# A change to a kernel

A Trainium2 kernel in raw Bass for eight cores. Each change is traced through the code before it is run; then its result is given, and at the end why.

## The reference

~~~python
import jax, jax.numpy as jnp
from jax import lax
import numpy as np
D_MODEL = 1024
BATCH = 8
SEQ = 4096
DEPTH = 2
N_EVEN = (DEPTH + 1) // 2
N_ODD = DEPTH // 2
EPS = 1e-6
A_WIDTH = D_MODEL // 2
CONV_WIDTH = 3
B_WIDTH = D_MODEL // 2
HG_HEADS = 4
HG_DK = B_WIDTH // HG_HEADS
HG_DV = B_WIDTH // HG_HEADS
HG_CHUNK = 64
IN0_SIZES = (A_WIDTH, A_WIDTH, A_WIDTH, B_WIDTH, B_WIDTH, B_WIDTH, B_WIDTH)
IN0_COLS = sum(IN0_SIZES)
IN0_SPLITS = tuple(int(s) for s in np.cumsum(IN0_SIZES)[:-1])
GM_WIDTH = D_MODEL
GM_GROUPS = 4
GM_CHUNK = 128
D_FF = 4 * D_MODEL
kernel_name = "hybrid_conv_hgrn2_gmlp_adaln"
def rmsnorm(x, g):
    xf = x.astype(jnp.float32)
    inv = lax.rsqrt(jnp.mean(xf * xf, axis=-1, keepdims=True) + EPS)
    return (xf * inv).astype(x.dtype) * g
def layernorm(x, g, b):
    xf = x.astype(jnp.float32)
    mu = jnp.mean(xf, axis=-1, keepdims=True)
    xc = xf - mu
    inv = lax.rsqrt(jnp.mean(xc * xc, axis=-1, keepdims=True) + EPS)
    return (xc * inv).astype(x.dtype) * g + b
def ada_modulation(c, w, b):
    m = jnp.einsum('bd,de->be', jax.nn.silu(c), w) + b
    return jnp.split(m[:, None, :], 6, axis=-1)
def short_conv_mixer(gate_b, gate_c, h, w_conv, b_conv):
    z = gate_c * h
    s = z.shape[1]
    zp = jnp.pad(z, ((0, 0), (CONV_WIDTH - 1, 0), (0, 0)))
    conv = b_conv
    for tap in range(CONV_WIDTH):
        conv = conv + zp[:, tap:tap + s, :] * w_conv[tap]
    return gate_b * conv
def hgrn2_mixer(q, f_logit, i, g, lower_bound, gain):
    f32 = jnp.float32
    bsz, s, _ = q.shape
    n_chunks = s // HG_CHUNK
    lb = lower_bound.astype(f32)
    f = lb + (1.0 - lb) * jax.nn.sigmoid(f_logit.astype(f32))
    log_f = jnp.log(f)
    k = 1.0 - f
    def to_chunks(t, d):
        return t.reshape(bsz, n_chunks, HG_CHUNK, HG_HEADS, d).transpose(1, 0, 3, 2, 4)
    qc = to_chunks(q.astype(f32), HG_DK)
    kc = to_chunks(k, HG_DK)
    lfc = to_chunks(log_f, HG_DK)
    vc = to_chunks(i.astype(f32), HG_DV)
    causal = jnp.tril(jnp.ones((HG_CHUNK, HG_CHUNK), dtype=bool))[:, :, None]
    def step(state, inp):
        qb, kb, lfb, vb = inp
        cum = jnp.cumsum(lfb, axis=2)
        o_inter = jnp.einsum('bhck,bhkv->bhcv', qb * jnp.exp(cum), state)
        diff = cum[:, :, :, None, :] - cum[:, :, None, :, :]
        decay = jnp.exp(jnp.where(causal, diff, -jnp.inf))
        scores = jnp.einsum('bhtk,bhtsk,bhsk->bhts', qb, decay, kb)
        o_intra = jnp.einsum('bhts,bhsv->bhtv', scores, vb)
        last = cum[:, :, -1:, :]
        k_dec = kb * jnp.exp(last - cum)
        new_state = (jnp.exp(last[:, :, 0, :])[..., None] * state
                     + jnp.einsum('bhck,bhcv->bhkv', k_dec, vb))
        return new_state, o_inter + o_intra
    s0 = jnp.zeros((bsz, HG_HEADS, HG_DK, HG_DV), f32)
    _, o = lax.scan(step, s0, (qc, kc, lfc, vc))
    o = o.transpose(1, 0, 3, 2, 4).reshape(bsz, s, HG_HEADS, HG_DV)
    o = o * lax.rsqrt(jnp.mean(o * o, axis=-1, keepdims=True) + EPS)
    o = o.reshape(bsz, s, HG_HEADS * HG_DV) * gain.astype(f32) * jax.nn.silu(g.astype(f32))
    return o.astype(q.dtype)
def spatial_gating_mixer(z, ln_g, ln_b, w_s, b_s):
    u, v = jnp.split(z, 2, axis=-1)
    v = layernorm(v, ln_g, ln_b)
    bsz, s, e = v.shape
    vc = v.reshape(bsz, s // GM_CHUNK, GM_CHUNK, GM_GROUPS, e // GM_GROUPS)
    mask = jnp.tril(jnp.ones((GM_CHUNK, GM_CHUNK), dtype=w_s.dtype))
    w = w_s * mask
    mixed = jnp.einsum('gts,bnsgd->bntgd', w, vc) + b_s.T[None, None, :, :, None]
    return u * mixed.reshape(bsz, s, e)
def setup_inputs(seed: int = 0) -> dict:
    key = jax.random.key(seed)
    ks = jax.random.split(key, 24)
    nrm = jax.random.normal
    D = D_MODEL
    inp = {}
    inp["x"] = nrm(ks[0], (BATCH, SEQ, D), jnp.float32)
    inp["c"] = nrm(ks[1], (BATCH, D), jnp.float32)
    inp["ada_w"] = nrm(ks[2], (DEPTH, D, 6 * D), jnp.float32) * D ** -0.5
    inp["ada_b"] = nrm(ks[3], (DEPTH, 6 * D), jnp.float32) * 0.02
    inp["norm_mix_g"] = 1.0 + 0.02 * nrm(ks[4], (DEPTH, D), jnp.float32)
    inp["norm_ffn_g"] = 1.0 + 0.02 * nrm(ks[5], (DEPTH, D), jnp.float32)
    inp["w_in0"] = nrm(ks[6], (N_EVEN, D, IN0_COLS), jnp.float32) * D ** -0.5
    inp["conv_w"] = nrm(ks[7], (N_EVEN, CONV_WIDTH, A_WIDTH), jnp.float32) * CONV_WIDTH ** -0.5
    inp["conv_b"] = 0.02 * nrm(ks[8], (N_EVEN, A_WIDTH), jnp.float32)
    inp["hg_lb"] = 0.5 * nrm(ks[9], (DEPTH + 1, B_WIDTH), jnp.float32)
    inp["hg_gain"] = 1.0 + 0.02 * nrm(ks[10], (N_EVEN, B_WIDTH), jnp.float32)
    inp["w_out0"] = nrm(ks[11], (N_EVEN, A_WIDTH + B_WIDTH, D), jnp.float32) * (A_WIDTH + B_WIDTH) ** -0.5
    inp["w_in1"] = nrm(ks[12], (N_ODD, D, 2 * GM_WIDTH), jnp.float32) * D ** -0.5
    inp["b_in1"] = 0.02 * nrm(ks[13], (N_ODD, 2 * GM_WIDTH), jnp.float32)
    inp["gm_ln_g"] = 1.0 + 0.02 * nrm(ks[14], (N_ODD, GM_WIDTH), jnp.float32)
    inp["gm_ln_b"] = 0.02 * nrm(ks[15], (N_ODD, GM_WIDTH), jnp.float32)
    inp["gm_ws"] = nrm(ks[16], (N_ODD, GM_GROUPS, GM_CHUNK, GM_CHUNK), jnp.float32) * GM_CHUNK ** -0.5
    inp["gm_bs"] = 1.0 + 0.02 * nrm(ks[17], (N_ODD, GM_GROUPS, GM_CHUNK), jnp.float32)
    inp["w_out1"] = nrm(ks[18], (N_ODD, GM_WIDTH, D), jnp.float32) * GM_WIDTH ** -0.5
    inp["w_ff1"] = nrm(ks[19], (DEPTH, D, D_FF), jnp.float32) * D ** -0.5
    inp["w_ff2"] = nrm(ks[20], (DEPTH, D_FF, D), jnp.float32) * D_FF ** -0.5
    inp["final_g"] = 1.0 + 0.02 * nrm(ks[21], (D,), jnp.float32)
    return inp
def reference(x, c, ada_w, ada_b, norm_mix_g, norm_ffn_g, w_in0, conv_w, conv_b,
              hg_lb, hg_gain, w_out0, w_in1, b_in1, gm_ln_g, gm_ln_b, gm_ws, gm_bs,
              w_out1, w_ff1, w_ff2, final_g):
    lower_bounds = jnp.cumsum(jax.nn.softmax(hg_lb.astype(jnp.float32), axis=0), axis=0)
    for layer in range(DEPTH):
        sh1, sc1, g1, sh2, sc2, g2 = ada_modulation(c, ada_w[layer], ada_b[layer])
        h = rmsnorm(x, norm_mix_g[layer]) * (1.0 + sc1) + sh1
        j = layer // 2
        if layer % 2 == 0:
            p = jnp.einsum('bsd,de->bse', h, w_in0[j])
            a_b, a_c, a_h, b_q, b_f, b_i, b_g = jnp.split(p, IN0_SPLITS, axis=-1)
            y_a = short_conv_mixer(a_b, a_c, a_h, conv_w[j], conv_b[j])
            y_b = hgrn2_mixer(b_q, b_f, b_i, b_g, lower_bounds[layer], hg_gain[j])
            y = jnp.einsum('bse,ed->bsd', jnp.concatenate([y_a, y_b], axis=-1), w_out0[j])
        else:
            z = jax.nn.gelu(jnp.einsum('bsd,de->bse', h, w_in1[j]) + b_in1[j])
            y = spatial_gating_mixer(z, gm_ln_g[j], gm_ln_b[j], gm_ws[j], gm_bs[j])
            y = jnp.einsum('bse,ed->bsd', y, w_out1[j])
        x = x + g1 * y
        h = rmsnorm(x, norm_ffn_g[layer]) * (1.0 + sc2) + sh2
        hid = jnp.square(jax.nn.relu(jnp.einsum('bsd,df->bsf', h, w_ff1[layer])))
        x = x + g2 * jnp.einsum('bsf,fd->bsd', hid, w_ff2[layer])
    return rmsnorm(x, final_g)
~~~

## The kernel

This version passes the check below. Parts that the changes do not touch are left out, as marked.

~~~python
import contextlib
import numpy as np
import concourse.bass as bass
import concourse.mybir as mybir
from concourse.bass_utils import run_bass_kernel_spmd
F32 = mybir.dt.float32
BF16 = mybir.dt.bfloat16
AF = mybir.ActivationFunctionType
ALU = mybir.AluOpType
D = 1024
S = 4096
TT = 512
NT = S // TT
# ... lines 14 to 26 left out
V_LNB = 192
# ... lines 28 to 52 left out
class DSem:
    __slots__ = ("h", "count", "last", "i")
    def __init__(self, handle, i):
# ... lines 56 to 58 left out
        self.last = None
# ... lines 60 to 64 left out
class Prog:
# ... lines 66 to 77 left out
    def dsem(self):
        n = len(self.dsems)
        if n == len(self.handles):
            self.handles.append(self.stack.enter_context(self.nc.semaphore("d%d" % n)))
        d = DSem(self.handles[n], n)
        self.dsems.append(d)
        return d
    def bank(self):
# ... lines 86 to 91 left out
        self.banks.append(b)
        return b
    def buf(self, name, lo, size):
        b = Buf(name, lo, lo + size)
        for o in self.ranged:
            if o.lo < b.hi and b.lo < o.hi:
                b.over.append(o)
                o.over.append(b)
        self.ranged.append(b)
        return b
    def op(self, q, fn, reads=(), writes=(), cost=0.1, dsem=None, table=None, nbytes=0, after=()):
# ... lines 103 to 105 left out
        preds = set(a.i for a in after if a is not None)
        for b in reads:
            assert b.w is not None or b.lo < 0, b.name
            if b.w is not None:
                preds.add(b.w)
            for x in b.over:
                if x.w is not None:
                    preds.add(x.w)
        for b in writes:
            if b.w is not None:
                preds.add(b.w)
            preds.update(b.r)
            for x in b.over:
                if x.w is not None:
                    preds.add(x.w)
                preds.update(x.r)
        if dsem is not None:
            if dsem.last is not None:
                preds.add(dsem.last)
            dsem.last = o.i
# ... lines 126 to 133 left out
        for b in reads:
            if b.w != o.i:
                b.r.append(o.i)
# ... lines 137 to 142 left out
        o.take = []
        o.holds = set(b.hold for b in list(reads) + list(writes) if b.hold is not None)
        for n in sorted(o.holds):
            if not self.banks[n].users:
                o.take.append(n)
            self.banks[n].users.append(o.i)
        for p in o.preds:
            self.ops[p].succs.append(o.i)
        self.ops.append(o)
# ... lines 152 to 154 left out
    def schedule(self):
# ... lines 156 to 168 left out
        for o in ops:
            if o.npred == 0:
                future[o.q].append((0.0, o.key, o.i))
        left = len(ops)
        while left:
            best = None
            for q in ENGINES:
                if avail[q]:
                    t = free[q]
                elif future[q]:
# ... lines 179 to 209 left out
            if q == "act" and o.table is not None and o.table != table:
                table = o.table
                order[q].append(("table", table))
# ... lines 213 to 222 left out
            for n in o.holds:
                busers[n] -= 1
                b = where[n]
                blast[b].append(o.i)
# ... lines 227 to 229 left out
            order[q].append(("op", o))
            glob.append(o)
            left -= 1
            for s_ in o.succs:
                x = ops[s_]
                x.npred -= 1
                if x.npred == 0:
# ... lines 237 to 242 left out
                    future[x.q].append((r, x.key, x.i))
# ... lines 244 to 246 left out
    def place_waits(self, glob, order):
# ... lines 248 to 252 left out
        for n, o in enumerate(glob):
# ... lines 254 to 256 left out
            for p in sorted(o.preds, key=lambda p: -pos[p]):
# ... lines 258 to 263 left out
                w.append((s, v))
# ... lines 265 to 278 left out
        for q in ENGINES:
            lst = []
            for kind, x in order[q]:
                if kind == "table":
                    lst.append(("t", x))
# ... lines 284 to 287 left out
                for s, v in best.items():
                    lst.append(("w", self.handle(s), v))
                if x.dsem is None:
                    lst.append(("o", x.fn, self.sem[q], 1))
                else:
                    lst.append(("o", x.fn, x.dsem.h, 16))
            self.q[q] = lst
        for q in ENGINES:
            if count[q]:
                self.q["sp"].append(("w", self.sem[q], count[q]))
        for d in self.dsems:
            if d.count:
                self.q["sp"].append(("w", d.h, d.count))
    def handle(self, s):
        return self.sem[s[1]] if s[0] == "q" else self.dsems[s[1]].h
    def emit(self, qn, eng):
        for th in self.q[qn]:
            if th[0] == "w":
                eng.wait_ge(th[1], th[2])
            elif th[0] == "t":
# ... lines 308 to 310 left out
SLOT = 8192
AR = 51680 * 4
KB = 1024
def build_program(ntiles=NT):
# ... lines 315 to 330 left out
    with contextlib.ExitStack() as stack:
# ... lines 332 to 345 left out
        ps = stack.enter_context(nc.psum_tensor("ps", [128, 8, 512], F32))
# ... lines 347 to 350 left out
        def record(P):
# ... lines 352 to 355 left out
            b_consts, b_vcol, b_small, b_sil, b_lb = Buf("consts"), Buf("vcol"), Buf("small"), Buf("sil"), Buf("lb")
            b_mod = [[Buf("mod%d_%d" % (l, g)) for g in range(6)] for l in range(2)]
            b_s1 = [[Buf("s1_%d_%d" % (l, w)) for w in range(2)] for l in range(2)]
            xsb = [[Buf("xs%d_%d" % (t, c)) for c in range(8)] for t in range(NT)]
            def view(off, shape, dtype):
# ... lines 361 to 371 left out
                elif len(shape) == 4:
                    v = v.rearrange("p (a b c) -> p a b c", b=shape[2], c=shape[3])
                return v, sz
            class Region:
                def __init__(self, start, end=AR):
                    self.o = int(start)
                    self.end = int(end)
                def take(self, name, shape, dtype, nbuf=1):
                    v, sz = view(self.o, shape, dtype)
                    sz = (sz + 31) // 32 * 32
                    per = sz // nbuf
                    bufs = [P.buf("%s%d" % (name, i), self.o + i * per, per) for i in range(nbuf)]
                    self.o += sz
                    assert self.o <= self.end, (name, self.o, self.end)
                    return v, bufs
# ... lines 387 to 396 left out
            def stt(out, in0, scalar, in1, op0, op1, reads, writes, cost=0.75):
                return P.op("dve", lambda e: e.scalar_tensor_tensor(out=out, in0=in0, scalar=scalar, in1=in1, op0=op0,
                                                                    op1=op1), reads, writes, cost)
# ... lines 400 to 405 left out
            def dma(q, out, in_, reads, writes, ds, nbytes, after=()):
                return P.op(q, lambda e: e.dma_start(out=out, in_=in_), reads, writes, 0.4, dsem=ds, nbytes=nbytes,
                            after=after)
# ... lines 409 to 412 left out
            def group8(bk, lhs, rhs, reads, n=8, start=True, stop=True, cost=1.73):
                pairs = [(lhs(k), rhs(k)) for k in range(n)]
                def f(e):
                    ins = None
                    for k, (a, b) in enumerate(pairs):
                        ins = mm(e, ps[:, bk, :], a, b, start and k == 0, stop and k == n - 1)
# ... lines 419 to 425 left out
            def vc(base, i):
                return vcol[:, base + i:base + i + 1]
            wslot = [P.buf("wslot%d" % k, k * SLOT, SLOT) for k in range(16)]
            wds = [P.dsem() for _ in range(16)]
            wlast = []
            def pool_dma(out, in_, reads, writes, ds, nbytes):
                o = dma("pool", out, in_, reads, writes, ds, nbytes, after=[wlast[-4]] if len(wlast) >= 4 else [])
                wlast.append(o)
# ... lines 434 to 444 left out
            RS = Region(196 * 1024)
# ... lines 446 to 452 left out
            for t in range(2):
                bk = next_main()
                P.op("pe", lambda e, t=t, bk=bk: e.transpose(out=ps[:, bk, 0:128], in_=vrow[:, t, :], identity=ident),
                     [b_vrow, b_consts], [bank[bk]], 0.3)
                P.op("dve", lambda e, t=t, bk=bk: e.tensor_copy(out=vcol[:, t * 128:(t + 1) * 128], in_=ps[:, bk, 0:128]),
                     [bank[bk]], [b_vcol], 0.3)
            act(siluc[:], vcol[:, V_C:V_C + 8], AF.Silu, [b_vcol], [b_sil], 0.25, T_SILU)
            act(etmp[:, 0:12], vcol[:, V_HGLB:V_HGLB + 12], AF.Exp, [b_vcol], [b_lb], 0.25, T_EXP)
            tt(etmp[:, 12:16], etmp[:, 0:4], etmp[:, 4:8], ALU.add, [b_lb], [b_lb], 0.1)
            tt(etmp[:, 12:16], etmp[:, 12:16], etmp[:, 8:12], ALU.add, [b_lb], [b_lb], 0.1)
            P.op("dve", lambda e: e.reciprocal(out=etmp[:, 12:16], in_=etmp[:, 12:16]), [b_lb], [b_lb], 0.1)
            tt(lbc[:, 0:4], etmp[:, 0:4], etmp[:, 12:16], ALU.mult, [b_lb], [b_lb], 0.1)
            ts(lbc[:, 4:8], lbc[:, 0:4], -0.5, 0.5, ALU.mult, ALU.add, [b_lb], [b_lb], 0.1)
            ts(lbc[:, 8:12], lbc[:, 0:4], 0.5, 0.5, ALU.mult, ALU.add, [b_lb], [b_lb], 0.1)
# ... lines 467 to 470 left out
            def ada_piece(l, pc, ap, b, ds):
# ... lines 472 to 474 left out
                def f(e):
                    ins = None
                    for es in range(2):
                        for kc in range(8):
                            ins = mm(e, ps[:, bk, es:es + 1], ap[:, kc, es * 128:(es + 1) * 128], siluc[:, kc:kc + 1],
# ... lines 480 to 484 left out
                tt(modc[:, col:col + 2], ps[:, bk, 0:2], vcol[:, V_ADAB + col:V_ADAB + col + 2], ALU.add,
                   [bank[bk], b_vcol], [b_mod[l][grp]], 0.15)
                if pc % 4 == 3 and grp in (1, 4):
# ... lines 488 to 490 left out
                    stt(s1c[:, o:o + 8], modc[:, l * 48 + grp * 8:l * 48 + grp * 8 + 8], 1.0, vcol[:, base:base + 8],
                        ALU.add, ALU.mult, [b_mod[l][grp], b_vcol], [b_s1[l][w]], 0.15)
            RM = Region(72 * KB, 144 * KB)
# ... lines 494 to 511 left out
            RM = Region(144 * KB, 160 * KB)
# ... lines 513 to 515 left out
            RM = Region(160 * KB, 176 * KB)
            xr, xrb = RM.take("xr", [128, 8, TT], F32, 8)
            RM = Region(176 * KB)
# ... lines 519 to 521 left out
            RM = Region(186.25 * KB)
# ... lines 523 to 533 left out
            xls = [P.dsem() for _ in range(8)]
            xss = [P.dsem() for _ in range(8)]
            nx = {}
            def x_load(ring, src, sbufs, c, t):
# ... lines 538 to 541 left out
                dma("sp", xr[:, s, :], src[c, :, t * TT:(t + 1) * TT], sbufs, [xrb[s]], xls[s], 1 << 18)
# ... lines 543 to 551 left out
            def norm_inv(bk, invB, b_inv):
                act(invB, ps[:, bk, :], AF.Ln, [bank[bk], b_small], [b_inv], 0.7, T_EXP, epsc[:, 0:1])
                act(invB, invB, AF.Exp, [b_inv], [b_inv], 0.6, T_EXP, scale=-0.5)
            def norm_b(l, which, t, src, sb_of, xr, xrb, h, hb, invB, b_inv, tmp, tmpb):
                sh = 0 if which == 0 else 3
                for c in range(8):
                    s = x_load((xr, xrb, 0), src, sb_of(t, c), c, t)
                    tb = c % 2
                    tt(tmp[:, tb, :], xr[:, s, :], invB, ALU.mult, [xrb[s], b_inv], [tmpb[tb]])
# ... lines 561 to 565 left out
            def m0_norm(t):
                p = t % 2
                norm(0, 0, t, x_d, lambda t, c: [], xr, xrb, hTs[p], hTbs[p],
                     invB, b_inv, tmp, tmpb)
            WV, WF, WQ, WG, WC, WH, WB, WO0, WO1 = range(9)
            win = {k: slot_view(k, "k") for k in range(9)}
            def m0_proj(t, slot, j, after=()):
# ... lines 573 to 575 left out
                group8(bk, lambda k: w[:, k, j * 128:(j + 1) * 128], lambda k: hTs[p][:, k, :],
                       [wslot[slot]] + hTbs[p] + list(after))
                return bk
            def m0_v(t, g):
                p = t % 2
                bk = next_main()
                w = win[WV]
                group8(bk, lambda k: hTs[p][:, k, g * 128:(g + 1) * 128], lambda k: w[:, k, :],
                       [wslot[WV]] + hTbs[p])
                act(vts[p][:, g, :], ps[:, bk, :], AF.Copy, [bank[bk]], [vtbs[p][g]])
            def m0_f(t, j):
                s = (j % 2) * 5
                bk = m0_proj(t, WF, j)
                act(G[:, s, :], ps[:, bk, :], AF.Tanh, [bank[bk]], [Gb[s]], table=T_SILU, scale=0.5)
            def m0_g(t, j):
                bk = m0_proj(t, WG, j)
                act(sg[:, j, :], ps[:, bk, :], AF.Silu, [bank[bk]], [sgb[j]], table=T_SILU)
            def c8(ap, t=64):
                return ap.rearrange("p (c t) -> p c t", t=t)
            def m0_gates(t, j):
# ... lines 596 to 604 left out
                ts(a2, a0, -1.0, 1.0, ALU.mult, ALU.add, [b0], [b2])
                P.op("dve", lambda e: e.tensor_tensor_scan(out=a3, data0=cmask, data1=a1, initial=0.0, op0=ALU.mult,
                                                           op1=ALU.add), [b1, b_consts], [b3], 1.22)
# ... lines 608 to 614 left out
                tt(el[:, u, :], c8(a4)[:, :, 31], c8(a4)[:, :, 63], ALU.mult, [b4], [elb[u]], 0.1)
                tt(KO(0), v4(a2), v4(a1), ALU.mult, [b2, b1], [Kb[u]])
                tt(KO(512), v4(a2), v4(a0), ALU.mult, [b2, b0], [Kb[u]])
                tt(KS0, KD0, c8(a4)[:, :, 63:64].to_broadcast([128, 8, 32]), ALU.mult,
                   [Kb[u], b4], [Kb[u]], 0.4)
                bk = m0_proj(t, WQ, j, [b3])
                stt(Q[:, 2 * u, :], ps[:, bk, :], la(j), a4, ALU.mult, ALU.mult, [bank[bk], b4, b_lb], [Qb[2 * u]])
                tt(c8(Q[:, 2 * u + 1, :])[:, :, 0:32], c8(Q[:, 2 * u, :])[:, :, 32:64],
                   c8(a4)[:, :, 31:32].to_broadcast([128, 8, 32]), ALU.mult, [Qb[2 * u], b4], [Qb[2 * u + 1]], 0.4)
            def m0_unit(t, j):
# ... lines 625 to 629 left out
                psT = ps[:, BT, :].bitcast(BF16)
# ... lines 631 to 639 left out
                def fS(e):
                    ins = None
                    for g in range(4):
                        for I in range(2):
                            lhs = Kf[:, u * 1568 + I * 512 + g * 128:u * 1568 + I * 512 + g * 128 + 128]
                            rhs = Q4[:, 0, 2 * g:2 * g + 2, I * 32:I * 32 + 32]
                            out = ps[:, BSC, g * 128:(g + 1) * 128].rearrange("p (c t) -> p c t", t=64)[:, :, I * 32:I * 32 + 32]
# ... lines 647 to 649 left out
                tt(scT[:, u, :].rearrange("p (g t) -> p g t", t=128), ps[:, BSC, :].rearrange("p (g t) -> p g t", t=128),
                   maskbd.unsqueeze(1).to_broadcast([128, 4, 128]), ALU.mult, [bank[BSC], b_consts], [scTb[u]])
                BU = [next_main(), next_main()]
                def fU(e):
                    ins = None
                    for half in range(2):
                        r0 = half * 64
                        for g in range(4):
                            ins = mm(e, ps[:, BU[half], g * 128:(g + 1) * 128], kdT[r0:r0 + 64, u, g * 128:(g + 1) * 128],
# ... lines 659 to 662 left out
                def fI(e):
                    ins = None
                    for g in range(4):
                        ins = mm(e, ps[:, BO, g * 128:(g + 1) * 128], vts[p][:, g, j * 128:(j + 1) * 128],
# ... lines 667 to 670 left out
                for c in range(8):
# ... lines 672 to 674 left out
                    stt(dst, src, el[:, u, c:c + 1], ps[:, bk, (c // 2) * 128:(c // 2) * 128 + 128], ALU.mult, ALU.add,
# ... lines 676 to 682 left out
                for part in range(2):
                    def fX(e, part=part):
                        ins = None
                        for c in range(part * 4, part * 4 + 4):
                            ins = mm(e, ps[:, BO, c * 64:(c + 1) * 64].rearrange("p (a t) -> p a t", t=32),
# ... lines 688 to 690 left out
                act(osq, ps[:, BO, :], AF.Square, [bank[BO]], [osqb])
                BZ = next_main()
                P.op("pe", lambda e: mm(e, ps[:, BZ, :], ones128[:], osq, True, True), [osqb, b_small], [bank[BZ]], 0.25)
                act(invo, ps[:, BZ, :], AF.Ln, [bank[BZ], b_small], [invob], 0.7, T_EXP, epsc[:, 0:1])
                act(invo, invo, AF.Exp, [invob], [invob], 0.6, T_EXP, scale=-0.5)
                stt(t1, ps[:, BO, :], vc(V_GAIN, j), sg[:, j, :], ALU.mult, ALU.mult, [bank[BO], osqb, sgb[j], b_vcol], [t1b])
                tt(ycB[:, j, :], t1, invo, ALU.mult, [t1b, invob], [ycBb[j]])
            def m0_conv(t, j):
                p = t % 2
                r = j % 2
                bk = m0_proj(t, WC, j)
                act(acv[:, r, :], ps[:, bk, :], AF.Copy, [bank[bk]], [acvb[r]])
                bk = m0_proj(t, WH, j, [acvb[r]])
                act(zz[:, r, 0:2], hal[:, j, 0:2], AF.Copy, [halb[j]], [zzb[r]], 0.22)
                tt(zz[:, r, 2:TT + 2], ps[:, bk, :], acv[:, r, :], ALU.mult, [bank[bk], acvb[r]], [zzb[r]])
                act(acc[:, r, :], zz[:, r, 2:TT + 2], AF.Identity, [zzb[r], b_vcol], [accb[r]], 0.75, bias=vc(V_CONVB, j),
                    scale=vc(V_CONVW, 8 + j))
                act(hal[:, j, 0:2], zz[:, r, TT:TT + 2], AF.Copy, [zzb[r]], [halb[j]], 0.22)
                for tap in (1, 0):
                    stt(acc[:, r, :], zz[:, r, tap:tap + TT], vc(V_CONVW, tap * 4 + j), acc[:, r, :], ALU.mult, ALU.add,
                        [zzb[r], accb[r], b_vcol], [accb[r]])
                bk = m0_proj(t, WB, j, [zzb[r]])
                tt(ycAs[p][:, j, :], ps[:, bk, :], acc[:, r, :], ALU.mult, [bank[bk], accb[r]], [ycAbs[p][j]])
            def m0_out(t):
                p = t % 2
                for c in range(8):
                    s = x_load((xr, xrb, 4), x_d, [], c, t)
                    bk = next_main()
                    w = win[WO0 + c // 4]
                    group8(bk, lambda k: w[:, k, (c % 4) * 128:(c % 4) * 128 + 128],
                           lambda k: ycAs[p][:, k, :] if k < 4 else ycB[:, k - 4, :],
                           [wslot[WO0 + c // 4]] + ycAbs[p] + ycBb)
                    stt(xr[:, s, :], ps[:, bk, :], mod(0, 2, c), xr[:, s, :], ALU.mult, ALU.add,
                        [bank[bk], xrb[s], b_mod[0][2]], [xrb[s]])
                    dma("sp", xs_d[c, :, t * TT:(t + 1) * TT], xr[:, s, :], [xrb[s]], [xsb[t][c]], xss[s], 1 << 18)
            for n in range(8):
                v, _ = view(n * 4096, [128, 8, 256], BF16)
                b = P.buf("ada0_%d" % n, n * 4096, 4096)
                ada_piece(0, n, v, b, P.dsem())
            xst = []
            for t in range(2):
                xv, xvb = Region(G0 if t == 0 else 7 * SLOT).take("x0_%d" % t, [128, 8, TT], F32, 8)
# ... lines 733 to 739 stand in the diff
            memset(Sc[:], 0.0, Scb)
            memset(Kf, 0.0, Kb)
            for t in range(2):
                xv, xvb = xst[t]
                h, hb = hTs[t], hTbs[t]
                for c in range(8):
                    act(h[:, c, :], xv[:, c, :], AF.Square, [xvb[c]], [hb[c]])
                bk = next_main()
                group8(bk, lambda k: onesD[:], lambda k: h[:, k, :], [b_small] + hb)
                norm_inv(bk, invB, b_inv)
                for c in range(8):
                    tt(xv[:, c, :], xv[:, c, :], invB, ALU.mult, [xvb[c], b_inv], [xvb[c]])
# ... lines 752 to 763 stand in the diff
                load_w(WO0 + k, "k", wo0v[:, :, k * 512:(k + 1) * 512])
            def m0_pair(t, j):
                for i in (j, j + 1):
                    m0_f(t, i)
                for i in (j, j + 1):
                    m0_g(t, i)
            def m0_step_ada(t, k):
                if t < 6:
                    for n in m0_ada[4 + 2 * t + k:5 + 2 * t + k]:
                        ada_piece(0, n, ad1, ad1b, ad1s)
            def ffn(l, final, m1s, m2s):
                w1 = [slot_view(k, "k") for k in m1s]
                w2 = [slot_view(k, "w") for k in m2s]
                v1 = wff1_d[l].rearrange("(kc p) e -> p kc e", p=128)
                v2 = wff2_d[l].rearrange("(fc p) d -> p fc d", p=128)
                ho, xo = (144, 128) if final else (128, 144)
                hid, hidb = Region(ho * KB).take("hid%d" % l, [128, 16, TT], BF16, 16)
                xa0, xab0 = Region(xo * KB).take("fx0%d" % l, [128, 8, TT], F32, 8)
                R = Region(160 * KB)
                xa1, xab1 = R.take("fx1%d" % l, [128, 8, TT], F32, 8)
                xas, xabs = [xa0, xa1], [xab0, xab1]
                h, hb = R.take("fh%d" % l, [128, 8, TT], BF16, 8)
                rt, rtb = R.take("frt%d" % l, [128, 2, TT], BF16, 2)
                R = Region(186.25 * KB)
                inv, (invb_,) = R.take("finv%d" % l, [128, TT], F32)
                if final:
                    tm, tmb = R.take("ftm%d" % l, [128, 1, TT], F32, 1)
                    fiv, (fivb,) = R.take("ffiv%d" % l, [128, TT], F32)
                    fsq, fsqb = R.take("fsq%d" % l, [128, 8, TT], BF16, 8)
                else:
                    tm, tmb = R.take("ftm%d" % l, [128, 2, TT], F32, 2)
                    adr = [R.take("fad%d_%d" % (l, i), [128, 8, 256], BF16) for i in range(2)]
                    ads = [P.dsem(), P.dsem()]
                lsem = [[P.dsem() for _ in range(4)] for _ in range(2)]
# ... lines 798 to 804 left out
                def norm_f(t):
# ... lines 806 to 810 left out
                    act(inv, ps[:, bk, :], AF.Ln, [bank[bk], b_small], [invb_], 0.7, T_EXP, epsc[:, 0:1])
                    act(inv, inv, AF.Exp, [invb_], [invb_], 0.6, T_EXP, scale=-0.5)
                    for c in range(8):
                        tb = c % len(tmb)
                        tt(tm[:, tb, :], xa[:, c, :], inv, ALU.mult, [xab[c], invb_], [tmb[tb]])
                        act(h[:, c, :], tm[:, tb, :], AF.Identity, [tmb[tb], b_mod[l][3], b_s1[l][1]], [hb[c]], 0.75,
                            bias=mod(l, 3, c), scale=scol(l, 1, c))
                def ff1(t, half):
                    for fl in range(16):
# ... lines 820 to 825 left out
                        act(rt[:, r, :], ps[:, bk, :], AF.Relu, [bank[bk]], [rtb[r]])
                        tt(hid[:, fl, :], rt[:, r, :], rt[:, r, :], ALU.mult, [rtb[r]], [hidb[fl]], 0.43)
                def ff2(t, half):
                    xa, xab = xas[t % 2], xabs[t % 2]
                    for c in range(8):
# ... lines 831 to 838 left out
                        stt(xa[:, c, :], ps[:, bk, :], mod(l, 5, c), xa[:, c, :], ALU.mult, ALU.add,
# ... lines 840 to 848 left out
                def final_norm(t):
# ... lines 850 to 852 left out
                    act(fiv, ps[:, bk, :], AF.Ln, [bank[bk], b_small], [fivb], 0.7, T_EXP, epsc[:, 0:1])
                    act(fiv, fiv, AF.Exp, [fivb], [fivb], 0.6, T_EXP, scale=-0.5)
                    for c in range(8):
                        stt(xa[:, c, :], xa[:, c, :], vc(V_FING, c), fiv, ALU.mult, ALU.mult,
                            [xab[c], fivb, b_vcol], [xab[c]])
                    store(t, out_d, [Buf("o") for _ in range(8)])
                def pre():
                    P.key_shift = -300
                    load(0)
                    norm_f(0)
                    P.key_shift = 0
                def run(hook):
                    for half in range(2):
                        for i in range(half * 4, half * 4 + 4):
                            load_w(m1s[i], "k", v1[:, :, i * 512:(i + 1) * 512])
                        for i in range(half * 4, half * 4 + 4):
                            load_w(m2s[i], "w", v2[:, i * 4:(i + 1) * 4, :])
                    for t in range(NT):
                        if not final and 1 <= t <= 6:
                            for n in range(4 * (t - 1), 4 * t):
                                ada_piece(1, n, adr[n % 2][0], adr[n % 2][1][0], ads[n % 2])
                        if t + 1 < NT:
                            load(t + 1)
                        ff1(t, 0)
                        ff2(t, 0)
                        ff1(t, 1)
                        if t + 1 < NT:
                            norm_f(t + 1)
                        if t == NT - 1 and hook is not None:
                            hook()
                        ff2(t, 1)
                        if final:
                            final_norm(t)
                        else:
                            store(t, xs_d, xsb[t])
                return pre, run
            def m1():
# ... lines 890 to 899 stand in the diff
                uT, ub = R.take("u", [128, 8, TT], BF16, 8)
                ym, ymb = R.take("ym", [128, 8, TT], BF16, 8)
                R = Region(128 * KB)
                gv, gvb = R.take("gv", [128, 8, 512], F32, 8)
                xr, xrb = R.take("m1x", [128, 8, TT], F32, 8)
                h1, hb1 = R.take("m1h1", [128, 8, TT], BF16, 8)
                t1, t1b = R.take("m1t", [128, 2, TT], F32, 2)
                R = Region(176 * KB)
                h0, hb0 = R.take("m1h0", [128, 8, TT], BF16, 8)
                hs, hbs = [h0, h1], [hb0, hb1]
                wmT, (wmb,) = R.take("wmT", [128, 4, 128], BF16)
                onb, (onbb,) = R.take("onb", [128, 128], BF16)
                st6, st6b = R.take("st6", [128, 4, 16], F32, 4)
                mv, (mvb,) = R.take("mv", [128, 4, 2], F32)
                rs, (rsb,) = R.take("rs", [128, 4], F32)
                nb, (nbb,) = R.take("nb", [128, 4], F32)
                R = Region(186.25 * KB)
                invB, (b_inv,) = R.take("m1inv", [128, TT], F32)
                tmp, tmpb = R.take("m1tmp", [128, 2, TT], F32, 2)
                bvB, (bvb,) = R.take("bvB", [128, D], F32)
                gp, gpb = R.take("gp", [128, 2, 512], F32, 2)
                xb = lambda t, c: [xsb[t][c]]
                nbk = {}
                def n1a(t):
                    nbk[t] = norm_a(t, xs_d, xb, xr, xrb, sq, sqb)
                def n1i(t):
                    norm_inv(nbk[t], invB, b_inv)
                def n1b(t):
                    norm_b(1, 0, t, xs_d, xb, xr, xrb, hs[t % 2], hbs[t % 2], invB, b_inv, tmp, tmpb)
                def v_mm(t, k):
                    h, hb = hs[t % 2], hbs[t % 2]
                    g, hh = k // 2, k % 2
                    bk = next_main()
                    w = wi[2 + hh]
                    group8(bk, lambda k: h[:, k, g * 128:(g + 1) * 128], lambda k: w[:, k, :], [wslot[hh]] + hb)
                    tt(gp[:, hh, :], ps[:, bk, :], bvB[:, hh * 512:(hh + 1) * 512], ALU.add, [bank[bk], bvb], [gpb[hh]])
                    act(gv[:, k, :], gp[:, hh, :], AF.Gelu_apprx_tanh, [gpb[hh]], [gvb[k]], table=T_GELU)
                    P.op("dve", lambda e: e.bn_stats(out=st6[:, g, hh * 6:hh * 6 + 6], in_=gv[:, k, :]),
                         [gvb[k]], [st6b[g]], 0.69)
                    if hh:
                        P.op("dve", lambda e: e.bn_aggr(out=mv[:, g, :], in_=st6[:, g, 0:12]), [st6b[g]], [mvb], 0.21)
                def v_rs():
                    act(rs, mv[:, :, 1], AF.Ln, [mvb, b_small], [rsb], 0.25, T_EXP, epsc[:, 0:1])
                    act(rs, rs, AF.Exp, [rsb], [rsb], 0.25, T_EXP, scale=-0.5)
                    stt(nb, mv[:, :, 0], -1.0, rs, ALU.mult, ALU.mult, [mvb, rsb], [nbb], 0.1)
                def v_ln():
                    for g in range(4):
                        gg = gv[:, 2 * g:2 * g + 2, :].rearrange("p a b -> p (a b)")
                        rd = [gvb[2 * g], gvb[2 * g + 1], rsb, nbb]
                        if g % 2 == 0:
                            act(vn[:, g, :], gg, AF.Identity, rd, [vnb[g]], 1.3, bias=nb[:, g:g + 1], scale=rs[:, g:g + 1])
                        else:
                            ts(vn[:, g, :], gg, rs[:, g:g + 1], nb[:, g:g + 1], ALU.mult, ALU.add, rd, [vnb[g]], 0.8)
                def u_mm(t, ec):
                    h, hb = hs[t % 2], hbs[t % 2]
                    bk = next_main()
                    w = wi[ec // 4]
                    group8(bk, lambda k: w[:, k, (ec % 4) * 128:(ec % 4) * 128 + 128], lambda k: h[:, k, :],
                           [wslot[2 + ec // 4]] + hb)
                    act(uT[:, ec, :], ps[:, bk, :], AF.Gelu_apprx_tanh, [bank[bk], b_vcol], [ub[ec]], 0.69, T_GELU,
                        vc(V_BIN1U, ec))
                def c_mm(ec):
                    bk = next_main()
                    def f(e):
                        ins = None
                        for g in range(4):
                            ins = mm(e, ps[:, bk, g * 128:(g + 1) * 128], vn[:, g, ec * 128:(ec + 1) * 128],
                                     wmT[:, ec // 2, :], True, True)
                        return ins
                    P.op("pe", f, vnb + [wmb], [bank[bk]], 0.4)
                    r = ec % 2
                    stt(t1[:, r, :].rearrange("p (g t) -> p g t", t=128),
                        ps[:, bk, :].rearrange("p (g t) -> p g t", t=128), vc(V_LNG, ec),
                        RB[:, ec, :].unsqueeze(1).to_broadcast([128, 4, 128]), ALU.mult, ALU.add,
                        [bank[bk], b_vcol, RBb[ec]], [t1b[r]])
                    tt(ym[:, ec, :], t1[:, r, :], uT[:, ec, :], ALU.mult, [t1b[r], ub[ec]], [ymb[ec]])
                def o_part(t):
                    for c in range(8):
                        s = x_load((xr, xrb, 4), xs_d, [xsb[t][c]], c, t)
                        bk = next_main()
                        w = wo[c // 4]
                        group8(bk, lambda k: w[:, k, (c % 4) * 128:(c % 4) * 128 + 128], lambda k: ym[:, k, :],
                               [wslot[4 + c // 4]] + ymb)
                        stt(xr[:, s, :], ps[:, bk, :], mod(l, 2, c), xr[:, s, :], ALU.mult, ALU.add,
                            [bank[bk], xrb[s], b_mod[l][2]], [xrb[s]])
                        dma("sp", xs_d[c, :, t * TT:(t + 1) * TT], xr[:, s, :], [xrb[s]], [xsb[t][c]], xss[s], 1 << 18)
                def pre():
                    P.key_shift = -300
                    d1, d2, d3 = P.dsem(), P.dsem(), P.dsem()
                    dma("sp", bvB, rows_d[0:1, R_BV:R_BV + D].partition_broadcast(128), [], [bvb], d1, 1 << 19)
                    dma("sp", bsB, rows_d[0:1, R_BS:R_BS + 512].partition_broadcast(128), [], [bsb], d2, 1 << 18)
                    dma("sp", ws, gmws_d.rearrange("g t s -> t g s"), [], [wsb], d3, 1 << 18)
                    tt(ws, ws, tril.unsqueeze(1).to_broadcast([128, 4, 128]), ALU.mult, [wsb, b_consts], [wsb])
                    memset(onb, 1.0, [onbb])
                    bk0 = next_main()
                    def f(e):
                        ins = None
                        for g in range(4):
                            ins = e.transpose(out=ps[:, bk0, g * 128:(g + 1) * 128], in_=ws[:, g, :], identity=ident)
                        return ins
                    P.op("pe", f, [wsb, b_consts], [bank[bk0]], 0.8)
                    act(wmT, ps[:, bk0, :].rearrange("p (g t) -> p g t", t=128), AF.Copy, [bank[bk0]], [wmb])
                    bk1 = next_main()
                    P.op("pe", lambda e: mm(e, ps[:, bk1, :], onb, wmT.rearrange("p g t -> p (g t)"), True, True),
                         [onbb, wmb], [bank[bk1]], 0.25)
                    for ec in range(8):
                        g = ec // 2
                        stt(RB[:, ec, :], ps[:, bk1, g * 128:(g + 1) * 128], vc(V_LNB, ec), bsB[:, g * 128:(g + 1) * 128],
                            ALU.mult, ALU.add, [bank[bk1], b_vcol, bsb], [RBb[ec]], 0.35)
                    n1a(0)
                    n1i(0)
                    n1b(0)
                    P.key_shift = 0
                def run():
                    for i in (2, 3, 0, 1):
                        load_w((i + 2) % 4, "k", w1v[:, :, i * 512:(i + 1) * 512])
                    for i in range(2):
                        load_w(4 + i, "k", wo1v[:, :, i * 512:(i + 1) * 512])
                    for k in range(8):
                        v_mm(0, k)
                    n1a(1)
                    v_rs()
                    n1i(1)
                    v_ln()
                    n1b(1)
                    for t in range(NT):
                        for k in range(8):
                            u_mm(t, k)
                            c_mm(k)
                            if t + 1 < NT:
                                v_mm(t + 1, k)
                            if k == 2 and t + 2 < NT:
                                n1a(t + 2)
                        if t + 1 < NT:
                            v_rs()
                            if t + 2 < NT:
                                n1i(t + 2)
                            v_ln()
                        if t + 2 < NT:
                            n1b(t + 2)
                        if t == NT - 1:
# ... lines 1041 to 1085 stand in the diff
            f0_run(m1_pre)
            m1_run()
            f1[1](None)
        handles, assign = [], None
        for _ in range(2):
            P = Prog(nc, stack, sems, handles, assign)
            record(P)
            P.schedule()
            assert assign is None or assign == P.where
            assign = P.where
        with nc.Block() as block:
            @block.tensor
            def _(e):
                P.emit("pe", e)
            @block.scalar
            def _(e):
                P.emit("act", e)
            @block.vector
            def _(e):
                P.emit("dve", e)
            @block.gpsimd
            def _(e):
                P.emit("pool", e)
            @block.sync
            def _(e):
                P.emit("sp", e)
    return nc
def make_consts():
    c = np.zeros((128, NCONST), np.float32)
    c[:, C_ID:C_ID + 128] = np.eye(128, dtype=np.float32)
    s = np.arange(128)[:, None]
    t = np.arange(128)[None, :]
    c[:, C_MBD:C_MBD + 128] = ((s // 64 == t // 64) & (s <= t)).astype(np.float32)
    c[:, C_TRIL:C_TRIL + 128] = (t <= s).astype(np.float32)
# ... lines 1120 to 1123 left out
def make_vecs(b, c, ada_b, norm_mix_g, norm_ffn_g, conv_w, conv_b, hg_lb, hg_gain, b_in1, final_g, gm_ln_g, gm_ln_b):
# ... lines 1125 to 1137 left out
    v[V_LNB:V_LNB + 8] = gm_ln_b[0].reshape(8, 128)
    return v
def make_in_maps(x, c, ada_w, ada_b, norm_mix_g, norm_ffn_g, w_in0, conv_w, conv_b, hg_lb, hg_gain, w_out0,
# ... lines 1141 to 1151 left out
    for b in range(NCORES):
# ... lines 1153 to 1156 left out
        maps.append(m)
# ... lines 1158 to 1166 left out
~~~

## The check

Each version is built for the chip and then run in the instruction-level simulator with its race detector on. The run must end, and the outputs must be finite and agree with the reference within bounds. A version can fail by a data race, a semaphore race, a deadlock, NaN or inf, wrong values, a read of memory that it has not written, or a refusal by the build. The simulator fills memory that was never written with NaN and refuses most reads of bytes that still belong to an earlier tile.

## Change 1, to the kernel above

~~~diff
--- before.py
+++ after.py
@@ -733,7 +733,7 @@
                 xst.append((xv, xvb))
                 for q in range(4):
                     dma("sp", xv[:, 2 * q:2 * q + 2, :], x_d[2 * q:2 * q + 2, :, t * TT:(t + 1) * TT].rearrange("c p t -> p c t"),
-                        [], xvb[2 * q:2 * q + 2], xls[t * 4 + q], 1 << 19)
+                        [], xvb[2 * q:2 * q + 2], xls[t * 4 + q], 1 << 19, after=wlast[-1:] if t else ())
             for k, ch in ((WV, 5), (WC, 1), (WH, 2), (WB, 0), (WF, 4), (WG, 6), (WQ, 3)):
                 load_w(k, "k", w0v[:, :, ch * 512:(ch + 1) * 512])
             memset(hal[:], 0.0, halb)
@@ -752,12 +752,10 @@
                     act(h[:, c, :], xv[:, c, :], AF.Identity, [xvb[c], b_mod[0][0], b_s1[0][0]], [hb[c]], 0.75,
                         bias=mod(0, 0, c), scale=scol(0, 0, c))
             m0_ada = [8, 9, 10, 11] + list(range(12, 24))
-            for t in range(2):
-                for g in range(4):
-                    m0_v(t, g)
-            for t in range(2):
-                for j in range(4):
-                    m0_conv(t, j)
+            for g in range(4):
+                m0_v(0, g)
+            for j in range(4):
+                m0_conv(0, j)
             for n in m0_ada[:4]:
                 ada_piece(0, n, ad1, ad1b, ad1s)
             for k in range(2):
@@ -890,10 +888,10 @@
                 l = 1
                 wi = [slot_view((k + 2) % 4, "k") for k in range(4)]
                 wo = [slot_view(4 + k, "k") for k in range(2)]
-                R = Region(80 * KB, 88 * KB)
-                RB, RBb = R.take("RB", [128, 8, 128], F32, 8)
+                R = Region(88 * KB, 96 * KB)
                 bsB, (bsb,) = R.take("bsB", [128, 512], F32)
                 ws, (wsb,) = R.take("ws", [128, 4, 128], F32)
+                RB, RBb = Region(120 * KB).take("RB", [128, 8, 128], F32, 8)
                 R = Region(88 * KB, 128 * KB)
                 sq, sqb = R.take("m1sq", [128, 8, TT], BF16, 8)
                 vn, vnb = R.take("vn", [128, 4, D], BF16, 4)
@@ -1041,45 +1039,41 @@
                             f1[0]()
                         o_part(t)
                 return pre, run
-            f1 = ffn(1, True, [6, 7, 8, 9, 2, 3, 11, 12], [0, 1, 10, 13, 4, 5, 14, 15])
+            f1 = ffn(1, True, [6, 7, 8, 9, 3, 11, 12, 13], [10, 0, 1, 2, 14, 4, 5, 15])
             m0_pair(0, 0)
             m0_gates(0, 0)
+            conv_next = [4]
+            def m0_conv_upto(n):
+                while conv_next[0] < min(n, 4 * NT):
+                    m0_conv(conv_next[0] // 4, conv_next[0] % 4)
+                    conv_next[0] += 1
+            AHEAD = 3
             for t in range(NT):
                 last = t == NT - 1
+                if 2 <= t + 1 < NT:
+                    m0_norm(t + 1)
                 m0_gates(t, 1)
                 m0_unit(t, 0)
-                if t >= 2:
-                    m0_conv(t, 0)
-                if 2 <= t + 1 < NT:
-                    m0_norm(t + 1)
+                m0_conv_upto(4 * t + 1 + AHEAD)
                 m0_pair(t, 2)
                 m0_gates(t, 2)
-                if last:
-                    m0_conv(t, 1)
                 m0_unit(t, 1)
-                if last:
-                    m0_conv(t, 2)
-                elif t >= 2:
-                    m0_conv(t, 1)
+                m0_conv_upto(4 * t + 2 + AHEAD)
                 m0_step_ada(t, 0)
                 m0_gates(t, 3)
-                if last:
-                    m0_conv(t, 3)
                 m0_unit(t, 2)
-                if t >= 2 and not last:
-                    m0_conv(t, 2)
+                m0_conv_upto(4 * t + 3 + AHEAD)
                 if t + 1 < NT:
                     m0_pair(t + 1, 0)
                     m0_gates(t + 1, 0)
                 m0_unit(t, 3)
-                if t >= 2 and not last:
-                    m0_conv(t, 3)
+                m0_conv_upto(4 * t + 4 + AHEAD)
                 m0_step_ada(t, 1)
-                if 2 <= t + 1 < NT:
+                if t + 1 < NT:
                     for g in range(4):
                         m0_v(t + 1, g)
                 if last:
-                    f0_pre, f0_run = ffn(0, False, [WV, WF, WG, WQ, WO0, WO1, 10, 11], [WC, WH, WB, 9, 12, 13, 14, 15])
+                    f0_pre, f0_run = ffn(0, False, [WC, WH, WB, WV, WO0, WO1, 10, 11], [WF, WG, WQ, 9, 12, 13, 14, 15])
                     f0_pre()
                 m0_out(t)
             m1_pre, m1_run = m1()
~~~

### Trace

**1. The hunks in order.**
- Hunk 1: the four `x0_1` loads gain `after=wlast[-1:]`, one more predecessor on the sp queue.
- Hunk 2: only tile 0 gets `m0_v` and `m0_conv` up front. This touches `vts`, `ycAs`, `zz`, `hal`.
- Hunk 3: in `m1`, `bsB` and `ws` move from 84..88 KB to 88..92 KB. `RB` moves from 80..84 KB to `Region(120 * KB)`, so 120..124 KB.
- Hunk 4: new slot lists for `f1` and `f0`. `m0_norm(t+1)` moves to the head of the iteration, convs run through `m0_conv_upto`, and `m0_v(t+1)` now also runs at t = 0.

**2. Hunk 1: can the added edge close a cycle or be empty?**
`wlast` holds pool DMAs recorded earlier. `op` turns `after` into indices of earlier ops, so every edge points backwards. An empty slice would add nothing. The `x0_1` buffer sits at `7 * SLOT`, 56..72 KB, on slots 7 and 8. The later loads of WO0 and WO1 go through `load_w(WO0 + k, ...)`, and those slots are ranged buffers found in `b.over`, so they wait for the last reader of `xv`. No cycle arises.

**3. Hunks 2 and 4: conv order by hand.**
`conv_next = [4]`, `AHEAD = 3`.
- t = 0: the limits are 4, 5, 6, 7. Nothing runs first, then indices 4, 5, 6, that is conv(1,0), (1,1), (1,2).
- t = 1: the limits are 8, 9, 10, 11, giving conv(1,3), (2,0), (2,1), (2,2).
- t = 4: the limits are 20..23, giving conv(4,3), (5,0), (5,1), (5,2).
- t = 7: the first limit is 32, giving conv(7,3). The later limits are clipped by `min(n, 4 * NT)`.

For each j the tiles ascend, so the `hal` carry is right. Every conv of tile t is recorded before `m0_out(t)`.

**4. Is `hTs` overwritten too soon?**
At the head of iteration t, `m0_norm(t+1)` writes `hTs[(t+1)%2]`, which held tile t-1. At t = 1 it writes `hTs[0]`. The readers of tile 0 are its v, f, g, q and conv projections, all recorded in the prologue or iteration 0. The next conv is (1,3), which reads `hTs[1]`. Conv(2,0) comes after the norm of tile 2. At t = 2, `hTs[1]` is rewritten after conv(1,3). At t = 6, `m0_norm(7)` replaces tile 5, whose last conv, (5,3), was in iteration 5. The record order is sound.

**5. Are `ycAs` and `vts` safe?**
During iteration t the convs of tile t+1 write `ycAs[(t+1)%2]`, last read by `m0_out(t-1)` at the end of iteration t-1. Iteration t-1 itself reaches only index 4t+2, still tile t, in the other buffer from the one that `m0_out(t-1)` reads. `m0_v(t+1, g)` fills the other `vts` half after `m0_unit(t, 3)` and before `m0_unit(t+1, 0)`. For t = 0 that covers tile 1, which the prologue no longer does. Nothing is read before it is written.

**6. The slot lists.**
With WV..WO1 = 0..8, `f0` has m1s = [4,5,6,0,7,8,10,11] and m2s = [1,3,2,9,12,13,14,15]. All sixteen are distinct. `f1` has m1s = [6,7,8,9,3,11,12,13] and m2s = [10,0,1,2,14,4,5,15], also distinct. `f0_pre` and `f1[0]` load no weights. The weights are loaded in `run`, and those loads are ordered after readers of overlapping buffers.

**7. Hunk 3: who else owns the new bytes when `m1_pre` runs?**
`f0_run(m1_pre)` passes the hook. In `run`, at t = 7, the order is `ff1(t, 1)`, then `hook()`, then `ff2(t, 1)`. So everything `m1_pre` writes must avoid what `ff2(7, 1)` still reads.
- `bsB` and `ws` at 88..92 KB lie in slot 11 (88..96 KB). Slot 11 is m1s[7], read by `ff1`, so it is finished.
- `m1sq` at 88..96 KB is also slot 11, written by `n1a(0)` after `bsB` and `ws` are consumed.
- `m1x` at 144..160 KB is `fx00`, the even-tile buffer; tile 7 is in `fx10`. `m1h0` at 176 KB replaces `fh0`, which `ff1(7,1)` has finished with.
- `RB` at 120..124 KB: slot 15 starts at 15 * 8192 = 122880 = 120 KB. Slot 15 is m2s[7] of `f0`.

**8. Does `ff2(7, 1)` need slot 15?**
`load_w(m2s[i], "w", v2[:, i * 4:(i + 1) * 4, :])` for i = 4..7 puts the second half's w2 rows in slots 12, 13, 14, 15. Slot 15 holds fc 28..31 as four rows of 1024 bf16, 8192 bytes, completely full. They are loaded once before the tile loop. The body of `ff2` is partly left out, but the second half of the hidden width has sixteen chunks and they are just these four slots.

Slot 10, where `RB` was, holds m1s[6] and is finished at the hook. The new place is a live weight.

**9. Does the tracker protect it?**
The eight `stt(RB[:, ec, :], ...)` ops write 4096 bytes per partition. `RBb` overlaps `wslot[15]`, so they wait for the reads already recorded, up to `ff2(6, 1)`. The reads of `ff2(7, 1)` are recorded afterwards, and `for x in b.over: preds.add(x.w)` makes them wait for the `RB` writes. The accesses are fully ordered: no race, no deadlock. The matmuls read `RB` where fc 28 and 29 should be, on every schedule, since the order is a data edge. The `key_shift` of -300 cannot undo it.

**10. What values result?**
Each fp32 of `RB` is read as two bf16. The upper half is a number near 1 instead of a weight of scale 1/64. The lower half is the low mantissa bits of `ps*ln_b + bs`, nearly random, since `ln_b` and `bs` are full fp32. About 1 in 256 such patterns has an all-ones exponent, NaN or inf. There are 1024 * 128 = 131072 of them, so roughly 500. Many more are enormous, around 1e30. Each even column d sees 256 such entries in its contraction, so most even columns of the tile 7 product turn NaN or inf. Even a zero hidden value times NaN is NaN. `stt(xa...)` adds this to x, the store sends it to `xs_d`, and the next layer's norm sums over all of D, spreading NaN over tile 7.

**11. Remaining check.**
In `m1`'s run, vn (96..104), u (104..112) and ym (112..120) end at 120 KB, so `RB` survives there. Its only bad neighbour is slot 15.

**12. Weighing.**
The reordering of layer 0 holds. The certain fault is `RB` over the live w2 slot 15 before `ff2(7, 1)`. It is ordered, hence not a race, and the bytes are initialised. Garbage bf16 patterns make non-finite values the expected first symptom, with merely wrong values the second candidate.

Verdict before the run: it produces NaN or inf (chance of passing: 4 in 100).

### Result

The version produced NaN or inf.

~~~text
NonfiniteError: sb_arena has 25 nan elements, 0.152587890625%
~~~

## Trying a fix

Steps 8 to 10 found it: `RB` in slot 15 before `ff2(7, 1)`. In the message, 25 is 0.152587890625% of 16384, one 128 by 128 weight block in `sb_arena`; its 8192 low halves make about 32 patterns with an all-ones exponent likely.

~~~diff
--- before.py
+++ after.py
@@ -1074,5 +1074,5 @@
                         m0_v(t + 1, g)
                 if last:
-                    f0_pre, f0_run = ffn(0, False, [WC, WH, WB, WV, WO0, WO1, 10, 11], [WF, WG, WQ, 9, 12, 13, 14, 15])
+                    f0_pre, f0_run = ffn(0, False, [WC, WH, WB, WV, WO0, WO1, 15, 11], [WF, WG, WQ, 9, 12, 13, 14, 10])
                     f0_pre()
                 m0_out(t)
~~~

Slot 15 becomes `m1s[6]`, last read by `ff1(7, 1)` before the hook, so `RB` lands on dead bytes. The live fc 28..31 rows sit in slot 10, which no printed buffer of `m1` uses and which `f1` reloads afterwards. The sixteen slots stay distinct and no space is added. The risk is a second fault in the layer 0 reordering, which the run reached only in part, or in left-out lines. Chance of passing: 88 in 100.

The patched version passed the check.

The run confirms the patched version whole, layer 0 reordering included; it was not run on a chip. The patch cures the fault. It gives up slot 10 to `f0` until `ff2(7, 1)` ends. Swapping 15 with 9 in `m2s` would likely serve too. Which slots `ff1` and `ff2` read stands in left-out lines; the try infers it from the two groups of loads in `run`. False: "reached only in part": `f0_run` follows every `m0_out`, so layer 0's mixer had run, its values unchecked.

## Why change 1 failed

The code decides this case: bytes must not be reused while an op recorded later still needs them. Dependencies follow the record order, so a write recorded first is ordered before that read. Before the change `RB` lay in slot 10, `m1s[6]` of `f0`, which the second `ff1` had finished with before the hook. A chip would be harmed too: the code orders the overwrite before the read.

The trace in hindsight. Steps 7 to 10 decided it, and they hold: the hook's place, the slot's address, its role in `f0`, and the bf16 reading of fp32 halves. The result settles the doubt of step 12, non-finite values before wrong ones, though the message points at an arena operand and not at the product that step 10 followed. Steps 8 and 9 rested on left-out lines of `ff2`, namely which slots it reads and that it lists them as reads; the element count and the pass of the patched version fit them. That the reordering of layer 0 holds is supported by the patched version, which keeps it.

To carry over. When a buffer moves in a hand-placed arena, or slot lists are permuted, map its bytes to the slot number and check whether any op recorded after the first write still needs that slot's old contents, especially where a hook prepares the next phase early. Dependency tracking by record order turns such an overlap into ordered garbage, not a race.
